# A change to a kernel

A Trainium2 kernel in raw Bass. Each change is traced through the code before it is run; then its result is given, and at the end why.

## The inputs

From the reference program:

~~~python
D_MODEL = 1024
BATCH = 1
SEQ = 256
DEPTH = 1
DEC_BATCH = 1
DEC_SEQ = 1024
PAST_LEN = 256
GRID_W = 64
N_HEADS = 8
HEAD_DIM = 64
V_DIM = 2 * HEAD_DIM
ATTN_WIDTH = N_HEADS * V_DIM
D_HYENA = D_MODEL // 2
HYENA_ORDER = 2
FILTER_EMB = 33
FILTER_HIDDEN = 64
D_FF = 4 * D_MODEL
ROPE_THETA = 10000.0
EPS = 1e-6
Q_BLOCK = 128
DECAY_TARGET = 1e-2
FAST_DECAY_PCT = 0.3
SLOW_DECAY_PCT = 1.5
Q_COLS = N_HEADS * 2 * HEAD_DIM
K_COLS = N_HEADS * 2 * HEAD_DIM
V_COLS = N_HEADS * V_DIM
HY_COLS = 3 * D_HYENA
GATE_COLS = 2 * D_MODEL
IN_COLS = Q_COLS + K_COLS + V_COLS + HY_COLS + GATE_COLS
SPLITS = (Q_COLS, Q_COLS + K_COLS, Q_COLS + K_COLS + V_COLS, Q_COLS + K_COLS + V_COLS + HY_COLS)
kernel_name = "diff_hyena_prefix_dit_step"
~~~

The reference program's inputs, by name, type and shape:

~~~text
x_prompt: float32 [1, 256, 1024]
x_sample: float32 [1, 1024, 1024]
cache_k: float32 [1, 1, 256, 8, 2, 64]
cache_v: float32 [1, 1, 256, 8, 128]
c: float32 [1, 1024]
c_ctx: float32 [1024]
w_ada: float32 [1, 1024, 6144]
b_ada: float32 [1, 6144]
norm1_g: float32 [1, 1024]
norm2_g: float32 [1, 1024]
w_in: float32 [1, 1024, 6656]
lam_q1: float32 [1, 64]
lam_k1: float32 [1, 64]
lam_q2: float32 [1, 64]
lam_k2: float32 [1, 64]
attn_subln_g: float32 [1, 128]
conv_w: float32 [1, 3, 1536]
conv_b: float32 [1, 1536]
filt_w1: float32 [1, 33, 64]
filt_b1: float32 [1, 64]
filt_w2: float32 [1, 64, 64]
filt_b2: float32 [1, 64]
filt_w3: float32 [1, 64, 2048]
filt_freq: float32 [1, 64]
hy_bias: float32 [1, 2, 512]
w_br_attn: float32 [1, 1024, 1024]
w_br_hy: float32 [1, 512, 1024]
w_out: float32 [1, 1024, 1024]
w_up: float32 [1, 1024, 4096]
w_down: float32 [1, 4096, 1024]
final_g: float32 [1024]
~~~

## The kernel

This version passes the check below. Parts that the changes do not touch are left out, as marked.

~~~python
from contextlib import ExitStack, contextmanager
import math
import numpy as np
import concourse.bass as bass
from concourse import mybir
F32 = mybir.dt.float32
F32R = mybir.dt.float32r
ALU = mybir.AluOpType
ACT = mybir.ActivationFunctionType
AX = mybir.AxisListType
P = 128
D = 1024
KD = D // P
CTX, LAT, PAST = 256, 1024, 256
# ... lines 15 to 18 left out
NC = len(CHUNKS)
BANKS = 2 * NC
HEADS, HD, VD = 8, 64, 128
CH = 512
CHT = CH // P
FF = 4 * D
EMB, HID = 33, 64
EPS = 1e-6
GRID_W = 64
Q_U, K_U, U_U, G_U = 8, 8, 12, 16
# ... lines 29 to 33 left out
class Room:
    def __init__(self, nc, name, ctx):
        self.nc, self.name, self.ctx, self.sems = nc, name, ctx, []
    def sb(self, name, shape, dt=F32):
        return self.ctx.enter_context(self.nc.sbuf_tensor(f"{self.name}_{name}", shape, dt))
    def bank(self, name):
        return self.ctx.enter_context(self.nc.psum_tensor(f"{self.name}_{name}", [P, 512], F32))
# ... lines 41 to 44 left out
    def sem(self, name):
        self.sems.append(self.nc.alloc_semaphore(name=f"{self.name}_{name}"))
        return self.sems[-1]
# ... lines 48 to 61 left out
def products(pe, out, w_hi, w_lo, x_hi, x_lo, first, last):
    pe.matmul(out, w_hi, x_hi, start=first, stop=False)
    pe.matmul(out, w_hi, x_lo, start=False, stop=False)
    return pe.matmul(out, w_lo, x_hi, start=False, stop=last)
N_QK = Q_U + K_U
QUARTERS = 4
NB = D // 512
# ... lines 69 to 75 left out
def stage_heads(nc, g, h_hi, h_lo):
# ... lines 77 to 80 left out
    with stage(nc, "hd") as st:
# ... lines 82 to 87 left out
        sin = [st.sb("qsin", [P, LAT]), st.sb("ksin", [P, LAT])]
# ... lines 89 to 93 left out
        bank = [st.bank(f"b{i}") for i in range(8)]
# ... lines 95 to 108 left out
        def _(sp):
            def load(j):
                if j >= 2:
                    sp.wait_ge(lo_done, j - 1)
                src = g.d["w_proj"][j // 2 + j % 2 * Q_U] if j < N_QK else g.d["w_v"][j - N_QK]
# ... lines 114 to 134 left out
            for n in range(N_QK):
# ... lines 136 to 144 left out
                for b in range(4):
                    dst, src = slice(32 * b, 32 * b + 32), slice(32 * (b ^ 1), 32 * (b ^ 1) + 32)
# ... lines 147 to 156 left out
            for x, (n, t) in enumerate(V_ORDER):
                sp.wait_ge(evac, QK_O + x + 1)
                cols = slice(n * 512, (n + 1) * 512)
                dst = g.v[t, :, cols]
# ... lines 161 to 258 left out
        def _(dve):
            def lower(n):
                dve.wait_ge(part_h, n + 1)
                dve.tensor_tensor(part_lo[:, 0:width(n)], qk[n % 2][:], part_hi[:, 0:width(n)], ALU.subtract
                                  ).then_inc(part_l, 1)
# ... lines 264 to 315 left out
def stage_attention(nc, g, h_hi, h_lo, l0_all):
    N = U_U + G_U
# ... lines 318 to 324 left out
    with stage(nc, "at") as st:
# ... lines 326 to 493 left out
        def _(act):
# ... lines 495 to 511 left out
            def weigh_middle(n):
# ... lines 513 to 517 left out
                for col, tok, m in AT:
                    ins = act.activation(acc[:, tok:tok + m], pad[n % 2][:, col:col + m], ACT.Identity,
                                         scale=cw[:, n, 1:2], bias=cw[:, n, 3:4])
# ... lines 521 to 561 left out
        def _(dve):
# ... lines 563 to 569 left out
            def combine(u):
# ... lines 571 to 575 left out
                dve.scalar_tensor_tensor(out=coef[:], in0=l0_all[:, u:u + 1], scalar=rl1[:], in1=g.neg_lam[:],
                                         op0=ALU.mult, op1=ALU.mult).then_inc(small, 1)
# ... lines 578 to 580 left out
                dve.scalar_tensor_tensor(out=a[:, 0:nk], in0=e[1][:, 0:nk], scalar=coef[:], in1=e[0][:, 0:nk],
                                         op0=ALU.mult, op1=ALU.add).then_inc(combined, 1)
            def weigh_left(n):
                dve.wait_ge(middle, n + 1)
                for col, tok, m in AT:
                    ins = dve.scalar_tensor_tensor(out=acc[:, tok:tok + m], in0=pad[n % 2][:, col - 1:col - 1 + m],
# ... lines 587 to 589 left out
            def weigh_right(n):
# ... lines 591 to 593 left out
                for col, tok, m in AT:
                    for at, to in ((0, slice(tok, tok + m // 2)),
                                   (m // 2, slice(tok + m - 1, tok + m // 2 - 1, -1))):
                        after = col + 1 + at
                        ins = dve.scalar_tensor_tensor(out=conv[:, to], in0=pad[n % 2][:, after:after + m // 2],
# ... lines 599 to 617 left out
def stage_attn_norm(nc, g, l0_all):
    N = HEADS * UNITS
# ... lines 620 to 622 left out
    with stage(nc, "an") as st:
        o_all = st.sb("o", [P, N, VD])
        o_in = [st.sem(f"o_in{h}") for h in range(HEADS)]
        sq = st.sb("sq", [P, 2, UNITS, VD])
        ss, e2, var, std, scale = (st.sb(n, [P, N]) for n in ("ss", "e2", "var", "std", "scale"))
        oT = st.sb("oT", [P, 2, T])
        banks = [st.bank(f"t{i}") for i in range(4)]
        squared, summed, small, stdd, scaled, turned, out = (
            st.sem(n) for n in ("squared", "summed", "small", "stdd", "scaled", "turned", "out"))
        stored = [st.sem(f"stored{s}") for s in range(2)]
        block = st.block()
        @block.sync
        def _(sp):
            for h in range(HEADS):
                sp.dma_start(o_all[:, h * UNITS:(h + 1) * UNITS], g.o[h]).then_inc(o_in[h], 16)
            for h in range(HEADS):
                sp.wait_ge(out, (h + 1) * HG)
                sp.dma_start(g.oT[h], oT[:, h % 2]).then_inc(stored[h % 2], 16)
            for s in range(2):
                sp.wait_ge(stored[s], 16 * HEADS // 2)
        @block.scalar
        def _(act):
# ... lines 645 to 651 left out
            for n in range(NG):
                h, u = divmod(n, HG)
                act.wait_ge(turned, n + 1)
                if h >= 2 and u == 0:
                    act.wait_ge(stored[h % 2], 16 * (h // 2))
                act.activation(oT[:, h % 2, u * G * P:(u + 1) * G * P], banks[n % 4][:, 0:G * P], ACT.Copy,
                               scale=g.subln[:]).then_inc(out, 1)
        @block.vector
        def _(dve):
            dve.tensor_tensor(e2[:], l0_all[:], l0_all[:], ALU.mult).then_inc(small, 1)
            for h in range(HEADS):
                dve.wait_ge(squared, h + 1)
                dve.tensor_reduce(ss[:, h * UNITS:(h + 1) * UNITS], sq[:, h % 2], AX.X, ALU.add).then_inc(summed, 1)
# ... lines 665 to 669 left out
            dve.reciprocal(scale[:], std[:]).then_inc(small, 1)
            dve.wait_ge(small, 3)
            for n in range(N):
                m = dve.tensor_scalar(o_all[:, n], o_all[:, n], scale[:, n:n + 1], VD ** 0.5, ALU.mult, ALU.mult)
                if n % G == G - 1:
                    m.then_inc(scaled, 1)
        @block.tensor
        def _(pe):
            for n in range(NG):
                pe.wait_ge(scaled, n + 1)
# ... lines 680 to 684 left out
LAT_FT, CTX_FT = LAT // P, CTX // P
FTILES = LAT_FT + CTX_FT
HALF_T = [LAT // 2 // P, CTX // 2 // P]
HT = sum(HALF_T)
KU = 4
TAB_SLOTS = 5
SPEC = 3
FILT_LAT_U, FILT_CTX_U = 2 * LAT_FT + 1, 2 * CTX_FT + 1
N_FILT_U = FILT_LAT_U + FILT_CTX_U
FWD_U = 2 * LAT_FT + 1
INV_U = 4 * HALF_T[0] + 1
TWO_PI_HI = 6.28125
TWO_PI_LO = 2 * math.pi - TWO_PI_HI
ROUND = 1.5 * 2.0 ** 23
# ... lines 699 to 718 stand in the diff
    PAIRS = HALF_T[0] + HALF_T[1]
    NL = 4 * HALF_T[0] + 1
    NX = 4 * HALF_T[1]
    SLOTS = [0]
    for p in range(PAIRS):
        SLOTS.append(SLOTS[-1] + (5 if p == 0 else 4))
    SPLITS = SLOTS[PAIRS]
    ITEMS = [("ada", n) for n in range(FIRST_ADA)] + [("x", k) for k in range(KD)] + [("h", k) for k in range(KD)]
    X_AT, H_AT = FIRST_ADA, FIRST_ADA + KD
    with stage(nc, "fd") as st:
# ... lines 729 to 732 left out
        OB = 4
        ob = [st.sb(f"ob{s}", [P, CH]) for s in range(OB)]
# ... lines 735 to 738 left out
        at = h_at + 2 * row
        w3_hi, w3_lo = (st.over(n, at + 2 * i * half, [P, 2, CH], F32R) for i, n in enumerate(("w3hi", "w3lo")))
        decay = st.over("decay", at + 4 * half, [P, 2 * HT, CH])
# ... lines 742 to 744 left out
        xc_lo = st.over("xclo", at + 14 * half, [P, NX, CH], F32R)
        diag = st.over("diag", at + (14 + NX) * half, [P, TT, P])
        emb = st.over("emb", x_at, [EMB, N])
        y, n_, h = (st.over(x, x_at + (i + 1) * row, [P, N]) for i, x in enumerate(("y", "n", "h")))
        w3_raw = st.over("w3raw", x_at + 4 * row, [P, 2, 2, CH])
        w3 = st.over("w3", x_at + 4 * row + 4 * half, [P, 2, CH])
        at = x_at + 4 * NL * CH
        w1, w2 = (st.over(n, at + 512 * i, [k, P]) for i, (n, k) in enumerate((("w1", EMB), ("w2", HID))))
# ... lines 753 to 759 stand in the diff
        a = st.sb("a", [P, KD, 2])
        tap_bank = [st.bank(f"tap{i}") for i in range(4)]
        bank = [st.bank(f"b{i}") for i in range(NB)]
        pm = st.bank("mod")[:, 0:FIRST_ADA * 2].rearrange("p (u s) -> p u s", s=2)
        lam_bank, sum_bank, spread_bank = tap_bank[3], bank[0], tap_bank[:NC]
        p_sum = sum_bank[:, 0:TT]
        (net_in, cond_in, w3_in, late_in, decay_in, cleared, made_const, sig, done, lam_mm, lam_e, w3s, net_mm, net_y,
# ... lines 767 to 781 stand in the diff
        def lo_of(x):
            return x_lo[:, x] if x < NL else xc_lo[:, x - NL]
        def slots_before(k):
            return k // PAIRS * SPLITS + SLOTS[k % PAIRS]
        def slots(p):
            if p < HALF_T[0]:
# ... lines 788 to 794 stand in the diff
            if c == 1:
                kind = 3 if even_tile(j) else 2
# ... lines 797 to 805 stand in the diff
        def _(sp):
            def load(i):
                if i >= STREAM:
                    kind, n = ITEMS[i - STREAM]
                    sp.wait_ge({"ada": ada_mm, "x": summed, "h": h_l}[kind], n + 1)
                kind, n = ITEMS[i]
                if kind == "ada":
                    dst, src = stream[i % STREAM][:, 0:D], g.d["w_ada"][n].rearrange("p k c -> p (k c)")
                else:
                    dst, src = stream[i % STREAM][:], g.d["xT"][n]
                sp.dma_start(dst, src).then_inc(stream_in[i % STREAM], 16)
            for dst, src in ((emb, g.d["emb"]), (w1, g.d["filt_w1"]), (vec, g.d["filt_vec"]), (w2, g.d["filt_w2"])):
                sp.dma_start(dst[:], src).then_inc(net_in, 16)
            for dst, src in ((raw, g.d["cond"]), (lam, g.d["lam"])):
                sp.dma_start(dst[:], src).then_inc(cond_in, 16)
            load(0)
            sp.dma_start(w3_raw[:], g.d["filt_w3"]).then_inc(w3_in, 16)
            load(1)
            sp.dma_start(decay[:], g.d["decay"]).then_inc(decay_in, 16)
            load(2)
# ... lines 826 to 843 stand in the diff
            pool.affine_select(out=g.ident[:], in_=g.ident[:], compare_op=ALU.not_equal, fill=1.0, base=0,
                               pattern=[[-1, P]], channel_multiplier=1).then_inc(made_const, 1)
            for o in range(2):
                for p in range(PAIRS):
                    if o == 0 and p == 1:
                        for m in range(TAB_SLOTS):
                            load_table(m)
                    for i, x in enumerate(slots(p)):
                        pool.wait_ge(split_hi, o * SPLITS + SLOTS[p] + i + 1)
                        pool.tensor_tensor(lo_of(x), eo[(o * PAIRS + p) % 2][:, i], hi_of(x), ALU.subtract
# ... lines 854 to 865 stand in the diff
            def modulation(count):
                for n in range(ada_at[0], ada_at[0] + count):
                    pe.wait_ge(*landed(n))
                    if n == 0:
                        pe.wait_ge(done, 1)
# ... lines 871 to 873 left out
                    mm.then_inc(ada_mm, 1)
                ada_at[0] += count
            def taps_of(o, p):
                k = o * PAIRS + p
                if k:
                    pe.wait_ge(mixed, k)
                for i in range(2):
                    tile = slice((2 * p + i) * P, (2 * p + i + 1) * P)
                    for f, w, start, stop in ((f_hi, w3_hi, True, False), (f_hi, w3_lo, False, False),
                                              (f_lo, w3_hi, False, True)):
                        for d in range(2):
                            rows = slice(HID * d, HID * d + HID)
                            mm = pe.matmul(tap_bank[2 * i + d][:], f[rows, tile], w[rows, o], start=start, stop=stop)
                            if i == 1 and stop:
                                mm.then_inc(taps, 1)
            def layer(n, i):
# ... lines 890 to 893 left out
                pe.matmul(bank[i][:, 0:m], w, x[:, at:at + m], start=True, stop=True).then_inc(net_mm, 1)
# ... lines 895 to 898 left out
            for i in range(NET):
                layer(0, i)
            modulation(1)
            for i in range(NET):
                layer(1, i)
# ... lines 904 to 910 stand in the diff
                    if o == 0:
                        pe.wait_ge(fs, 2 * (2 if p < PAIRS - 1 and p >= 2 else 1 if p < 2 else NET))
                    taps_of(o, p)
                    modulation(ADA_BY_PAIR[k])
                if o:
                    pe.wait_ge(diag_done, 1)
                    pe.wait_ge(mixed, 2 * PAIRS)
                    for c, (at, m) in enumerate(CHUNKS):
# ... lines 919 to 925 stand in the diff
                    pe.wait_ge(tab_in[m % TAB_SLOTS], 16 * (m // TAB_SLOTS + 1))
# ... lines 927 to 944 stand in the diff
                    mm.then_inc(token_sums, 1)
        @block.scalar
        def _(act):
            def split(o, p):
                k = o * PAIRS + p
                act.wait_ge(made, k + 1)
                for i, x in enumerate(slots(p)):
                    act.activation(hi_of(x), eo[k % 2][:, i], ACT.Copy).then_inc(split_hi, 1)
            def square(k):
# ... lines 954 to 965 stand in the diff
                if k == 0:
                    act.wait_ge(spec_mm, CTX_DONE)
                for s, (at, m) in enumerate(SEGS):
                    ins = act.activation(h_hi[:, k, at:at + m], stream[i % STREAM][:, at:at + m], ACT.Identity,
                                         bias=g.mod[:, k, s:s + 1])
# ... lines 971 to 975 left out
            for n in range(2):
                for i, (at, m) in enumerate(NET_CH):
                    act.wait_ge(net_y, n * NET + i + 1)
                    act.activation(h[:, at:at + m], y[:, at:at + m], ACT.Sin).then_inc(net_h, 1)
                    if n == 0 and i == 0:
                        act.wait_ge(w3s, 2)
                        act.activation(w3_hi[:], w3[:], ACT.Copy).then_inc(w3s, 1)
                    if n == 1:
                        act.wait_ge(net_h, NET + i + 1)
                        act.activation(f_hi[:, at:at + m], h[:, at:at + m], ACT.Copy).then_inc(fs, 1)
# ... lines 986 to 1006 stand in the diff
        def _(dve):
            steps = [0]
            def step(ins):
                ins.then_inc(step_done, 1)
                steps[0] += 1
                dve.wait_ge(step_done, steps[0])
# ... lines 1013 to 1017 left out
            def sine_argument(n, i):
                at, m = NET_CH[i]
                cols = slice(at, at + m)
                dve.wait_ge(net_mm, n * NET + i + 1)
# ... lines 1022 to 1031 left out
            def pair(o, p):
                k = o * PAIRS + p
                eo_k = eo[k % 2]
                if k >= 2:
                    dve.wait_ge(split_lo, slots_before(k - 1))
                dve.wait_ge(taps, 2 * k + 2)
                lat = p < HALF_T[0]
                dst = t if lat else eo_k
                for i in range(2):
                    for d in range(2):
                        ins = dve.tensor_tensor(dst[:, 2 * d + i], tap_bank[2 * i + d][:], decay[:, 2 * p + i], ALU.mult)
                ins.then_inc(mixed, 1)
                dve.wait_ge(mixed, k + 1)
                if lat:
                    for i in range(2):
                        dve.tensor_tensor(eo_k[:, 2 * i], t[:, 2 * i], t[:, 2 * i + 1], ALU.add)
                        ins = dve.tensor_tensor(eo_k[:, 2 * i + 1], t[:, 2 * i], t[:, 2 * i + 1], ALU.subtract)
                    step(ins)
                if p == 0:
                    step(dve.tensor_copy(eo_k[:, 4], eo_k[:, 0]))
                    step(dve.tensor_copy(eo_k[0:1, 4], eo_k[0:1, 1]))
                    step(dve.tensor_copy(eo_k[0:1, 1], t[0:1, 0]))
                    step(dve.tensor_copy(eo_k[0:1, 2], t[0:1, 3]))
                dve.sem_inc(made, 1)
            def sum_up(k):
                dve.wait_ge(squared, k + 1)
                sq = stream[(X_AT + k) % STREAM]
                if k == 0:
                    dve.tensor_copy(acc[:], sq[:]).then_inc(summed, 1)
# ... lines 1061 to 1066 stand in the diff
                for s, (at, m) in enumerate(SEGS):
                    x = stream[i % STREAM][:, at:at + m]
                    ins = dve.scalar_tensor_tensor(out=x, in0=x, scalar=a[:, k, s:s + 1], in1=acc[:, at:at + m],
                                                   op0=ALU.mult, op1=ALU.mult)
                ins.then_inc(xa_done, 1)
            def lower(k):
                i = H_AT + k
                dve.wait_ge(h_h, k + 1)
                for s, (at, m) in enumerate(SEGS):
                    ins = dve.scalar_tensor_tensor(out=h_lo[:, k, at:at + m], in0=stream[i % STREAM][:, at:at + m],
                                                   scalar=g.mod[:, k, s:s + 1], in1=h_hi[:, k, at:at + m], op0=ALU.add,
                                                   op1=ALU.subtract)
                ins.then_inc(h_l, 1)
# ... lines 1080 to 1089 left out
            dve.tensor_tensor(w3[0:HID], w3_raw[0:HID, 0], w3_raw[0:HID, 1], ALU.add).then_inc(w3s, 1)
            dve.tensor_tensor(w3[HID:P], w3_raw[HID:P, 0], w3_raw[HID:P, 1], ALU.subtract).then_inc(w3s, 1)
# ... lines 1092 to 1096 left out
            for i in range(NET):
                sine_argument(1, i)
                if i == 0:
                    dve.wait_ge(w3s, 3)
                    const(dve.tensor_tensor(w3_lo[:], w3[:], w3_hi[:], ALU.subtract))
                at, m = NET_CH[i]
                dve.wait_ge(fs, 2 * i + 1)
                dve.tensor_tensor(f_lo[:, at:at + m], h[:, at:at + m], f_hi[:, at:at + m], ALU.subtract
# ... lines 1105 to 1121 stand in the diff
                dve.reciprocal(rstd[:], std[:]).then_inc(rstd_done, 1)
                dve.wait_ge(rstd_done, 1)
                for tt in range(TT):
                    ins = dve.tensor_scalar(diag[:, tt], g.ident[:], rstd[:, tt:tt + 1], None, ALU.mult)
                ins.then_inc(diag_done, 1)
            dve.wait_ge(ada_mm, FIRST_ADA)
            dve.wait_ge(late_in, 16 * 6)
            for s in range(2):
                ins = dve.tensor_tensor(g.mod[:, 0:FIRST_ADA, s], pm[:, :, s], g.bada[:, 0:FIRST_ADA], ALU.add)
            ins.then_inc(mod_done, 1)
            dve.tensor_scalar(g.subln[:], g.subln[:], 1.0 - LAM_INIT, None, ALU.mult)
            dve.wait_ge(mod_done, 1)
            for s in range(2):
                ins = dve.scalar_tensor_tensor(out=a[:, :, s], in0=g.mod[:, KD:2 * KD, s], scalar=1.0, in1=g.n1[:],
                                               op0=ALU.add, op1=ALU.mult)
# ... lines 1137 to 1147 stand in the diff
    return slice(first + tile * P, first + (tile + 1) * P)
def folded_columns(mirror, tile):
    if not mirror:
        return stored_columns(mirror, tile)
    first, L, tile = (CTX, LAT, tile) if tile < HALF_T[0] else (0, CTX, tile - HALF_T[0])
    last = first + L - 1 - tile * P
    return slice(last, last - P if last >= P else None, -1)
def stage_turn(nc, g, z):
    with stage(nc, "tu") as st:
        conv = st.sb("conv", [P, 2 * CHT, T])
        x1 = st.sb("x1", [P, 2, HT, CH])
        bank = [st.bank(f"b{i}") for i in range(4)]
        turned, moved, x1_out = (st.sem(x) for x in ("turned", "moved", "x1_out"))
        conv_in = [st.sem(f"conv_in{s}") for s in range(2)]
# ... lines 1162 to 1172 left out
        def _(pe):
            for n, (src, tile, mirror) in enumerate(JOBS):
                if n % (2 * HT) == 0:
                    pe.wait_ge(conv_in[src], 16 * CHT)
# ... lines 1177 to 1183 left out
        def _(act):
            for n, (src, tile, mirror) in enumerate(JOBS):
                act.wait_ge(turned, n + 1)
                dst = x1[:, mirror, tile] if src else z[mirror][:, tile]
                act.activation(dst, bank[n % 4][:], ACT.Copy).then_inc(moved, 1)
# ... lines 1189 to 1213 left out
def stage_hyena(nc, g, z):
    with stage(nc, "hy") as st:
# ... lines 1216 to 1218 left out
        spec = [st.sb(f"spec{s}", [P, SPEC, CH]) for s in range(2)]
# ... lines 1220 to 1223 left out
        bank = [st.bank(f"b{i}") for i in range(8)]
        names = ("bias_in", "runs", "folded", "fold_hi", "fold_lo", "fwd_read", "g_ready", "g_hi", "g_lo", "biased",
                 "p_copied", "q_read", "zdone", "step")
        (bias_in, runs, folded, fold_hi, fold_lo, fwd_read, g_ready, g_hi, g_lo, biased, p_copied, q_read, zdone,
         step_sem) = (st.sem(x) for x in names)
        tab_in = [st.sem(f"tab_in{s}") for s in range(TAB_SLOTS)]
        spec_in = [st.sem(f"spec_in{s}") for s in range(2)]
        gate_in = [st.sem(f"gate_in{s}") for s in range(2)]
# ... lines 1232 to 1238 left out
        def _(pe):
            for o in range(2):
                for j in range(FTILES):
# ... lines 1242 to 1246 left out
                    for c in range(2):
# ... lines 1248 to 1254 left out
                        t_hi, t_lo = (tab[m % TAB_SLOTS][:, h] for h in range(2))
# ... lines 1256 to 1259 left out
                for i in range(HT):
# ... lines 1261 to 1263 left out
                    for q in range(2):
                        for half in range(2):
                            hi, lo = (gs_hi, gs_lo) if half else (gc_hi, gc_lo)
                            odd = half ^ q
# ... lines 1268 to 1274 left out
                            t_hi, t_lo = (tab[m % TAB_SLOTS][:, h] for h in range(2))
# ... lines 1276 to 1351 left out
        def _(dve):
            n_steps = [0]
            def step(ins):
# ... lines 1355 to 1378 left out
            for o in range(2):
                for j in range(FTILES):
                    n = o * FTILES + j
                    w, sp_, c, s = scr[n % 2], spec[n % 2], bank[2 * (n % 2)], bank[2 * (n % 2) + 1]
# ... lines 1383 to 1422 left out
def stage_hyena_out(nc, g, z):
    JOBS = [(m, tile) for tile in range(HT) for m in range(2)]
    with stage(nc, "ho") as st:
        x2 = st.sb("x2", [P, CHT, T])
        o = st.sb("o", [P, CHT, T])
        bank = [st.bank(f"b{i}") for i in range(4)]
        x_in, turned, gated, stored = (st.sem(x) for x in ("x_in", "turned", "gated", "stored"))
# ... lines 1430 to 1458 left out
def stage_merge(nc, g):
    K = HEADS + CHT
    with stage(nc, "mg") as st:
# ... lines 1462 to 1467 left out
        bank = [[st.bank(f"{x}{c}") for c in range(NC)] for x in "ah"]
        raw_in, gate_in, stored = ([st.sem(f"{n}{s}") for s in range(2)] for n in ("raw_in", "gate_in", "stored"))
        o_in = [st.sem(f"o_in{s}") for s in range(RAW)]
        hi_done, lo_done, o_h, o_l, sig, mm, gated, summed = (
            st.sem(x) for x in ("hi_done", "lo_done", "oh_h", "oh_l", "sig", "mm", "gated", "summed"))
# ... lines 1473 to 1553 left out
        def _(dve):
# ... lines 1555 to 1559 left out
            for n in range(KD):
                dve.wait_ge(sig, n + 1)
                for c, (at, m) in enumerate(CHUNKS):
                    dve.wait_ge(mm, n * NC + c + 1)
                    for h in range(2):
                        part = gate[n % 2][:, h, at:at + m]
# ... lines 1566 to 1568 left out
GEMM_BANKS = 4
# ... lines 1570 to 1589 left out
def stage_tail(nc, g):
# ... lines 1591 to 1594 left out
    for x, (kind, unit, _, _) in enumerate(JOBS):
# ... lines 1596 to 1602 left out
    with stage(nc, "tl") as st:
# ... lines 1604 to 1620 left out
        bank = [st.bank(f"b{i}") for i in range(GEMM_BANKS)]
# ... lines 1622 to 1625 left out
        x_in, hi_done, lo_done, m_h, m_l, mm, added, relu, squared, u_h, u_l, a_done = (st.sem(x) for x in (
            "x_in", "hi_done", "lo_done", "m_h", "m_l", "mm", "added", "relu", "squared", "u_h", "u_l", "a_done"))
        sq_done, summed, sums, var_done, std_done, rstd_done, diag_done, spread, xa_done, h_h, h_l, scaled, stored = (
# ... lines 1629 to 1659 left out
        def _(act):
# ... lines 1661 to 1670 left out
            def square(norm, q, n, cols):
                if q % SQ >= 2 or norm:
                    act.wait_ge(summed, q - 1)
                act.activation(sq[norm][:, q % 2, cols], x1[:, n, cols], ACT.Square).then_inc(sq_done, 1)
# ... lines 1675 to 1829 left out
        def _(dve):
            def add(x):
# ... lines 1832 to 1840 left out
            def sum_up(norm, q, cols, first):
                dve.wait_ge(sq_done, q + 1)
                if first:
                    dve.tensor_copy(acc[norm][:, cols], sq[norm][:, q % 2, cols]).then_inc(summed, 1)
                else:
                    dve.wait_ge(summed, q)
                    dve.tensor_tensor(acc[norm][:, cols], acc[norm][:, cols], sq[norm][:, q % 2, cols], ALU.add
                                      ).then_inc(summed, 1)
# ... lines 1849 to 1878 left out
            def finish(j, k):
# ... lines 1880 to 1883 left out
                dve.scalar_tensor_tensor(out=x1[:, k, at:at + m], in0=x1[:, k, at:at + m], scalar=g.fg[:, k:k + 1],
                                         in1=p_r[c][:, 0:m], op0=ALU.mult, op1=ALU.mult).then_inc(scaled, 1)
            for s in range(2):
                ins = dve.scalar_tensor_tensor(out=a[:, :, s], in0=g.mod[:, SCALE2:SCALE2 + KD, s], scalar=1.0,
                                               in1=g.n2[:], op0=ALU.add, op1=ALU.mult)
            ins.then_inc(a_done, 1)
            for k in range(KD):
                dve.wait_ge(m_h, k + 1)
                dve.tensor_tensor(lo[:, k], m_raw[k % RAW][:], hi[:, k], ALU.subtract).then_inc(m_l, 1)
            dve.wait_ge(x_in, 16)
            dve.wait_ge(a_done, 1)
# ... lines 1895 to 1950 left out
    g.spec = dram("s_spec", (2, FTILES, P, SPEC, CH))
# ... lines 1952 to 1973 left out
            z = [zs.sb(n, [P, HT, CH]) for n in ("F", "M")]
# ... lines 1975 to 1988 left out
    return np.ascontiguousarray(np.stack([u, d], axis=1)).reshape(-1, P, KD, P)
def head_order(w):
    return w.reshape(w.shape[:-1] + (-1, 2, 2, 16)).swapaxes(-3, -2).reshape(w.shape)
def rope_tables():
    n = HD // 4
    inv = np.float32(10000.0) ** (-np.arange(n, dtype=np.float32) / np.float32(n))
    pos = np.arange(LAT)
    ang = [(p.astype(np.float32)[None, :] * inv[:, None]).astype(np.float64) for p in (pos // GRID_W, pos % GRID_W)]
    both = np.concatenate(ang, axis=0)
    cos, sin = np.cos(both), np.sin(both)
    cos, sin = np.concatenate([cos] * 4), np.concatenate([-sin, sin, -sin, sin])
    q_cos = np.concatenate([np.ones((P, CTX)), cos], axis=1) * HD ** -0.5
# ... lines 2001 to 2014 stand in the diff
    b = a.view(np.uint32)
    return ((b + 0x7FF + ((b >> 12) & 1)) & np.uint32(0xFFFFF000)).view(np.float32)
def two_parts(a):
    a = np.ascontiguousarray(a, dtype=np.float32)
    hi = rounded(a)
    return np.ascontiguousarray(np.stack([hi, rounded(a - hi)], axis=2))
def twice(a, axis):
    return np.ascontiguousarray(np.concatenate([a, a], axis=axis))
def table_tiles(a):
    t = a.reshape(-1, P, P).transpose(1, 0, 2)
    return np.concatenate([t, np.zeros((P, KU - t.shape[1], P))], axis=1)
def filter_tables():
    out = []
# ... lines 2028 to 2042 stand in the diff
    def cs(L, times, freqs, sine):
        ang = math.pi * (times[:, None] + 0.5) * freqs[None, :] / L
        a = np.sin(ang) if sine else np.cos(ang)
        if sine and freqs[0] == 0:
            a[:, 0] = np.sin(math.pi * (times + 0.5))
        return a
    fl, fc = frequencies(LAT).astype(np.float64), frequencies(CTX).astype(np.float64)
# ... lines 2050 to 2053 left out
    for i in range(HALF_T[0]):
        for q in range(2):
            for sine in range(2):
                odd = sine ^ q
                out.append(table_tiles(cs(LAT, tl[i * P:(i + 1) * P], fl[half * odd:half * (odd + 1)], sine).T))
    out.append(np.stack([cs(CTX, tc, fc[P * (s ^ q):P * (s ^ q) + P], s).T for q in range(2) for s in range(2)],
                        axis=1))
    return np.stack(out).astype(np.float32)
def filter_rows():
    embs, decays = [], []
    bands = (EMB - 1) // 2
    deltas = np.linspace(math.log(1e-2) / 0.3, math.log(1e-2) / 1.5, CH, dtype=np.float32).astype(np.float64)
    for L in (LAT, CTX):
        k = filter_times(L)
        t = np.linspace(0.0, 1.0, L, dtype=np.float32).astype(np.float64)[k]
        w = (np.float32(2.0 * math.pi) * np.arange(L, dtype=np.float32) / np.float32(L)).astype(np.float64)[k]
        f = np.linspace(1e-4, bands - 1, bands, dtype=np.float32).astype(np.float64)
        embs.append(np.concatenate([t[None], np.cos(f[:, None] * w), -np.sin(f[:, None] * w)]))
        decays.append(np.exp(-t[:, None] * np.abs(deltas)))
# ... lines 2073 to 2081 stand in the diff
    q_end, k_end, v_end = D, 2 * D, 3 * D
    a = {
        "xT": np.ascontiguousarray(x.T).reshape(KD, P, T),
        "cond": np.ascontiguousarray(np.stack([i["c_ctx"], i["c"][0]]).reshape(2, KD, P).transpose(2, 1, 0)),
        "b_ada": tiles_T(i["b_ada"][0]), "n1": tiles_T(i["norm1_g"][0]), "n2": tiles_T(i["norm2_g"][0]),
# ... lines 2087 to 2127 left out
~~~

## The check

Each version is built for the chip and then run in the instruction-level simulator with its race detector on. The run must end, and the outputs must be finite and agree with the reference within bounds. A version can fail by a data race, a semaphore race, a deadlock, NaN or inf, wrong values, a read of memory that it has not written, or a refusal by the build. The simulator fills memory that was never written with NaN and refuses most reads of bytes that still belong to an earlier tile. The race detector takes semaphore waits and drains, with what follows from them, as order. Queue order serves between TensorE's matmuls and transposes, except in the row-tile case below; on another engine it does not order a compute instruction's write after an earlier compute instruction's read, whatever the distance. It also counts as data races, when nothing orders them, two engines on one PSUM bank and 32-partition quadrant, reads included; two matmuls from different row tiles of one tiling mode into one bank and quadrant; and two Pool instructions in which different Q7 cores both read or both write the same 16 partitions, the cores being counted from each operand's start partition. A wait on an engine's compute instruction covers its earlier compute instructions. Most reads of SBUF or PSUM bytes last written under another tensor's name are refused, padding included.

## Change 1, to the kernel above

~~~diff
--- before.py
+++ after.py
@@ -699,20 +699,30 @@
 PI_F = 3.1415925
 def even_tile(j):
     return j < LAT_FT // 2 if j < LAT_FT else j - LAT_FT < CTX_FT // 2
+def partner(j):
+    return j + 1 if j < LAT_FT // 2 else j + LAT_FT // 4
 def filter_units():
-    lat = [(j, c) for j in range(LAT_FT) for c in range(2)]
     ctx = [(LAT_FT + j, c) for j in range(CTX_FT) for c in range(2)]
-    return ctx + [(LAT_FT, 2)] + lat + [(0, 2)]
+    low = [j for j in range(LAT_FT) if j % 2 == 0 and j < LAT_FT // 2 or LAT_FT // 2 <= j < 3 * LAT_FT // 4]
+    return ctx + [(LAT_FT, 2), (1, 2)] + [(j, c) for j in low for c in range(2)]
+def filter_runs():
+    out = []
+    for u, (j, c) in enumerate(filter_units()):
+        out += [(u, "only")] if j >= LAT_FT or c == 2 else [(u, "odd"), (u, "even")]
+    return out
 STREAM = 3
 ADA_FIRST, ADA_BY_PAIR = 5, [3, 2, 2, 2, 2, 0, 0, 0, 0, 0]
-EARLY = {8: 0, 15: 1}
+EARLY = {6: 0, 9: 1}
 NET_CH = [(0, 512), (512, 512), (1024, 256)]
 def stage_head(nc, g, h_hi, h_lo, h_at):
     LAM_INIT = 0.8 - 0.6 * math.exp(0.0)
     NB = 3
-    UN = filter_units()
-    M = len(UN)
-    CTX_DONE = M + FILT_CTX_U
+    UN, RUNS_OF = filter_units(), filter_runs()
+    M, R = len(UN), len(RUNS_OF)
+    CTX_DONE = R + FILT_CTX_U
+    RUN_AT = [x for x, (_, part) in enumerate(RUNS_OF) if part != "even"] + [R]
+    EVENS = [sum(part == "even" for _, part in RUNS_OF[:x]) for x in range(R + 1)]
+    BY_SP = 2 * R - 6
     N = CTX + LAT
     NET = len(NET_CH)
     assert ADA_FIRST + sum(ADA_BY_PAIR) == FIRST_ADA
@@ -753,7 +763,7 @@
         lam = st.over("lam", at + 1024, [1, 4 * HD])
         lam_b, lam_p = st.over("lamb", at + 2048, [P, 2 * HD]), st.over("lamp", at + 2560, [P, 2, HD])
         vec = st.sb("vec", [P, 3])
-        wf = st.sb("wf", [P, FTILES])
+        wf = st.sb("wf", [P, 2 * FTILES])
         raw, sg = st.sb("cond", [P, KD, 2]), st.sb("sg", [P, KD, 2])
         lam_s, lam_x = st.sb("lams", [P, 2]), st.sb("lamx", [P, 2])
         var, std, rstd = (st.sb(x, [P, TT]) for x in ("var", "std", "rstd"))
@@ -767,15 +777,15 @@
          net_h, fs) = (st.sem(x) for x in (
             "net_in", "cond_in", "w3_in", "late_in", "decay_in", "cleared", "made_const", "sig", "done", "lam_mm", "lam_e",
             "w3s", "net_mm", "net_y", "net_h", "fs"))
-        (taps, mixed, split_hi, split_lo, spec_mm, scaled, step_done, made, ada_mm, mod_done, a_done) = (
-            st.sem(x) for x in ("taps", "mixed", "split_hi", "split_lo", "spec_mm", "scaled", "step_done", "made",
-                                "ada_mm", "mod_done", "a_done"))
+        (taps, mixed, split_hi, split_lo, spec_mm, scaled, crossed, step_done, made, ada_mm, mod_done, a_done, nothing) = (
+            st.sem(x) for x in ("taps", "mixed", "split_hi", "split_lo", "spec_mm", "scaled", "crossed", "step_done",
+                                "made", "ada_mm", "mod_done", "a_done", "nothing"))
         (squared, summed, token_sums, var_done, std_done, rstd_done, diag_done, spread, r_done, xa_done, h_h, h_l) = (
             st.sem(x) for x in ("squared", "summed", "token_sums", "var_done", "std_done", "rstd_done", "diag_done",
                                 "spread", "r_done", "xa_done", "h_h", "h_l"))
         stream_in = [st.sem(f"stream_in{s}") for s in range(STREAM)]
         tab_in = [st.sem(f"tab_in{s}") for s in range(TAB_SLOTS)]
-        stored = [st.sem(f"stored{s}") for s in range(OB)]
+        stored, stored_late = ([st.sem(f"{x}{s}") for s in range(OB)] for x in ("stored", "late"))
         block = st.block()
         def hi_of(x):
             return x_hi[:, x] if x < NL else xc_hi[:, x - NL]
@@ -788,7 +798,8 @@
                 base = [p, HALF_T[0] + p, 2 * HALF_T[0] + p, 3 * HALF_T[0] + p]
                 return base + ([4 * HALF_T[0]] if p == 0 else [])
             return [NL + k for k in range(4)]
-        def operands(j, c):
+        def operands(u):
+            j, c = UN[u]
             H = HALF_T[0]
             if j >= LAT_FT:
                 return [NL + 0, NL + 1] if c != 1 else [NL + 2, NL + 3]
@@ -797,9 +808,48 @@
             else:
                 kind = 0 if even_tile(j) else 1
             out = [kind * H + k for k in range(H)]
-            if c != 1 and LAT_FT // 4 <= j < LAT_FT // 2:
+            if c == 0 and j == LAT_FT // 4:
                 out[0] = 4 * H
-            return out
+            return out[:H // 2] if c == 2 else out
+        def unit_end(m):
+            return m // M * R + RUN_AT[m % M + 1]
+        def evens(x):
+            return x // R * EVENS[R] + EVENS[x % R]
+        def weight_of(x):
+            j, c = UN[RUNS_OF[x % R][0]]
+            return partner(j) if j < LAT_FT and c == 1 else j
+        def evacuated(eng, x):
+            if RUNS_OF[x % R][1] == "even":
+                eng.wait_ge(crossed, evens(x) + 1)
+            else:
+                eng.wait_ge(scaled, x - evens(x) + 1)
+        def stores(x):
+            o, (u, part) = x // R, RUNS_OF[x % R]
+            j, c = UN[u]
+            rest = slice(1, P)
+            out, sp_ = ob[x % OB], g.spec[o]
+            if (j, c) == (0, 0):
+                if part == "odd":
+                    return [(sp_[0, 0:1, 2, :], out[0:1]), (sp_[1, rest, 0, :], out[rest])]
+                return [(sp_[0, :, 0, :], out[:]), (sp_[0, rest, 2, :], out[rest])]
+            if (j, c) == (1, 2):
+                return [(sp_[1, 0:1, 0, :], out[0:1])]
+            if (j, c) == (0, 1) and part == "even":
+                return [(sp_[0, rest, 1, :], out[rest])]
+            return [(sp_[partner(j) if part == "odd" else j, :, c, :], out[:])]
+        def sent(x):
+            return (stored if x < BY_SP else stored_late)[x % OB]
+        def stored_by(x):
+            first = x % OB if x < BY_SP else BY_SP + (x - BY_SP) % OB
+            return sent(x), 16 * sum(len(stores(y)) for y in range(first, x + 1, OB))
+        def store(eng, x):
+            u, part = RUNS_OF[x % R]
+            if part == "odd":
+                evacuated(eng, x + 1)
+            else:
+                evacuated(eng, x)
+            for dst, src in stores(x):
+                eng.dma_start(dst, src).then_inc(sent(x), 16)
         def landed(i):
             return stream_in[i % STREAM], 16 * (i // STREAM + 1)
         @block.sync
@@ -826,18 +876,21 @@
             for dst, src in ((g.bada, g.d["b_ada"]), (g.n1, g.d["n1"]), (g.n2, g.d["n2"]), (g.fg, g.d["fg"]),
                              (g.subln, g.d["subln"]), (wf, g.d["wf"])):
                 sp.dma_start(dst[:], src).then_inc(late_in, 16)
+            for o in range(2):
+                sp.dma_start(g.spec[o, 0, 0:1, 1, :], g.d["none"]).then_inc(nothing, 16)
             for i in range(STREAM, len(ITEMS)):
                 load(i)
+            for x in range(BY_SP, 2 * R):
+                store(sp, x)
+            for x in range(BY_SP - OB, 2 * R):
+                sp.wait_ge(*stored_by(x))
+            sp.wait_ge(nothing, 32)
         @block.gpsimd
         def _(pool):
             def load_table(m):
-                used = slice(0, len(operands(*UN[m % M])))
+                used = slice(0, len(operands(m % M)))
                 pool.dma_start(tab[m % TAB_SLOTS][:, :, used], g.d["filt_tab"][m % M][:, :, used]
                                ).then_inc(tab_in[m % TAB_SLOTS], 16)
-            def store(m):
-                pool.wait_ge(scaled, m + 1)
-                o, (j, c) = m // M, UN[m % M]
-                pool.dma_start(g.spec[o, j, :, c, :], ob[m % OB][:]).then_inc(stored[m % OB], 16)
             pool.memset(g.ident[:], 0.0).then_inc(cleared, 1)
             pool.memset(g.ones[:], 1.0).then_inc(made_const, 1)
             pool.wait_ge(cleared, 1)
@@ -854,12 +907,12 @@
                                            ).then_inc(split_lo, 1)
                 for u in range(M):
                     m = o * M + u
-                    pool.wait_ge(spec_mm, m + 1)
                     if m + TAB_SLOTS < 2 * M:
+                        pool.wait_ge(spec_mm, unit_end(m))
                         load_table(m + TAB_SLOTS)
-                    store(m)
-            for s in range(OB):
-                pool.wait_ge(stored[s], 16 * (2 * M // OB))
+                    for x in range(o * R + RUN_AT[u], o * R + RUN_AT[u + 1]):
+                        if x < BY_SP:
+                            store(pool, x)
         @block.tensor
         def _(pe):
             ada_at = [0]
@@ -904,7 +957,7 @@
                 modulation(1)
             modulation(ADA_FIRST - 1 - NET)
             for o in range(2):
-                for p in range(len(EARLY) if o else 0, PAIRS):
+                for p in range(PAIRS if o == 0 else 0):
                     k = o * PAIRS + p
                     if k == 0:
                         pe.wait_ge(done, 6)
@@ -919,7 +972,7 @@
                         mm = pe.matmul(spread_bank[c][:, 0:m], g.ones[:], diag[:, at // P:(at + m) // P, :], start=True,
                                        stop=True)
                     mm.then_inc(spread, 1)
-                for u, (j, c) in enumerate(UN):
+                for u in range(M):
                     m = o * M + u
                     if o == 0 and u in EARLY:
                         taps_of(1, EARLY[u])
@@ -927,18 +980,25 @@
                     t_hi, t_lo = (tab[m % TAB_SLOTS][:, i] for i in range(2))
                     if u == 0:
                         pe.wait_ge(split_lo, (o + 1) * SPLITS)
-                    if m >= NB:
-                        pe.wait_ge(scaled, m - NB + 1)
                     if o and u == 0:
                         pe.wait_ge(var_done, 1)
-                    ops = operands(j, c)
-                    for k, x in enumerate(ops):
-                        mm = products(pe, bank[m % NB][:], t_hi[:, k], t_lo[:, k], hi_of(x), lo_of(x), k == 0,
-                                      k == len(ops) - 1)
-                    mm.then_inc(spec_mm, 1)
+                    ops = list(enumerate(operands(u)))
+                    parts = [ops] if RUN_AT[u + 1] - RUN_AT[u] == 1 else [ops[2:], ops[:2]]
+                    for i, part in enumerate(parts):
+                        x = o * R + RUN_AT[u] + i
+                        if x >= NB:
+                            evacuated(pe, x - NB)
+                        for k, tile in part:
+                            mm = products(pe, bank[x % NB][:], t_hi[:, k], t_lo[:, k], hi_of(tile), lo_of(tile),
+                                          k == part[0][0], k == part[-1][0])
+                        mm.then_inc(spec_mm, 1)
                 if o == 0:
+                    for p in range(len(EARLY), PAIRS):
+                        taps_of(1, p)
                     pe.wait_ge(summed, KD)
-                    pe.wait_ge(scaled, M)
+                    evacuated(pe, R - 1)
+                    evacuated(pe, R - 2)
+                    evacuated(pe, R - 3)
                     for tt in range(TT):
                         mm = pe.matmul(p_sum[:, tt:tt + 1], acc[:, tt * P:(tt + 1) * P], g.ones[:, 0:1], start=True,
                                        stop=True)
@@ -954,12 +1014,12 @@
                 i = X_AT + k
                 act.wait_ge(*landed(i))
                 act.activation(stream[i % STREAM][:], stream[i % STREAM][:], ACT.Square).then_inc(squared, 1)
-            def scale(m):
-                act.wait_ge(spec_mm, m + 1)
-                if m >= OB:
-                    act.wait_ge(stored[m % OB], 16 * (m // OB))
-                j = UN[m % M][0]
-                act.activation(ob[m % OB][:], bank[m % NB][:], ACT.Copy, scale=wf[:, j:j + 1]).then_inc(scaled, 1)
+            def scale(x):
+                act.wait_ge(spec_mm, x + 1)
+                if x >= OB:
+                    act.wait_ge(*stored_by(x - OB))
+                w = weight_of(x)
+                act.activation(ob[x % OB][:], bank[x % NB][:], ACT.Copy, scale=wf[:, w:w + 1]).then_inc(scaled, 1)
             def shift(k):
                 i = H_AT + k
                 act.wait_ge(xa_done, k + 1)
@@ -986,21 +1046,24 @@
             act.wait_ge(late_in, 16 * 6)
             for p in range(PAIRS):
                 split(0, p)
-            for u in range(M):
-                scale(u)
-                if u % 2 and u // 2 < KD:
-                    square(u // 2)
+            for x in range(R):
+                if RUNS_OF[x][1] != "even":
+                    scale(x)
+                if x % 2 and x // 2 < KD:
+                    square(x // 2)
+            act.wait_ge(spec_mm, R)
+            for p in range(PAIRS):
+                split(1, p)
             act.wait_ge(var_done, 1)
             act.activation(std[:], var[:], ACT.Sqrt).then_inc(std_done, 1)
-            for p in range(PAIRS):
-                split(1, p)
             act.wait_ge(spread, 1)
             for c, (at, m) in enumerate(CHUNKS):
                 ins = act.activation(acc[:, at:at + m], spread_bank[c][:, 0:m], ACT.Copy)
             ins.then_inc(r_done, 1)
-            for u in range(M):
-                scale(M + u)
-                k, odd = divmod(u - FILT_CTX_U, 2)
+            for x in range(R):
+                if RUNS_OF[x][1] != "even":
+                    scale(R + x)
+                k, odd = divmod(x - FILT_CTX_U, 2)
                 if odd == 0 and 0 <= k < KD:
                     shift(k)
         @block.vector
@@ -1061,6 +1124,20 @@
                 else:
                     dve.wait_ge(summed, k)
                     dve.tensor_tensor(acc[:], acc[:], sq[:], ALU.add).then_inc(summed, 1)
+            def cross(x):
+                u = RUNS_OF[x % R][0]
+                j, c = UN[u]
+                high = ob[(x - 1) % OB]
+                dve.wait_ge(spec_mm, x + 1)
+                dve.wait_ge(scaled, x - evens(x))
+                if x >= OB:
+                    dve.wait_ge(*stored_by(x - OB))
+                w = weight_of(x)
+                dve.scalar_tensor_tensor(out=ob[x % OB][:], in0=bank[x % NB][:], scalar=wf[:, w:w + 1], in1=high[:],
+                                         op0=ALU.mult, op1=ALU.add)
+                w, op = (w, ALU.subtract) if c == 0 else (FTILES + w, ALU.add)
+                dve.scalar_tensor_tensor(out=high[:], in0=bank[x % NB][:], scalar=wf[:, w:w + 1], in1=high[:],
+                                         op0=ALU.mult, op1=op).then_inc(crossed, 1)
             def multiply(k):
                 i = H_AT + k
                 dve.wait_ge(*landed(i))
@@ -1105,17 +1182,22 @@
                                   ).then_inc(fs, 1)
             dve.wait_ge(decay_in, 16)
             for o in range(2):
-                for p in range(len(EARLY) if o else 0, PAIRS):
-                    if o == 0 and p == 0:
-                        dve.wait_ge(fs, 2 * NET)
-                    pair(o, p)
                 if o:
                     break
-                for u in range(M):
-                    if u in EARLY:
+                for p in range(PAIRS):
+                    if p == 0:
+                        dve.wait_ge(fs, 2 * NET)
+                    pair(0, p)
+                for x in range(R):
+                    u = RUNS_OF[x][0]
+                    if u in EARLY and RUN_AT[u] == x:
                         pair(1, EARLY[u])
-                    if u % 2 and u // 2 < KD:
-                        sum_up(u // 2)
+                    if RUNS_OF[x][1] == "even":
+                        cross(x)
+                    if x % 2 and x // 2 < KD:
+                        sum_up(x // 2)
+                for p in range(len(EARLY), PAIRS):
+                    pair(1, p)
                 dve.wait_ge(token_sums, 1)
                 dve.tensor_scalar(var[:], p_sum[:], 1.0 / D, EPS, ALU.mult, ALU.add).then_inc(var_done, 1)
                 dve.wait_ge(std_done, 1)
@@ -1137,11 +1219,15 @@
             ins.then_inc(a_done, 1)
             dve.wait_ge(a_done, 1)
             dve.wait_ge(r_done, 1)
-            for k in range(KD + 1):
-                if k < KD:
-                    multiply(k)
-                if k:
-                    lower(k - 1)
+            multiply(0)
+            for x in range(R):
+                if RUNS_OF[x][1] == "even":
+                    cross(R + x)
+                k, odd = divmod(x - FILT_CTX_U, 2)
+                if odd == 0 and 0 <= k < KD:
+                    if k + 1 < KD:
+                        multiply(k + 1)
+                    lower(k)
 def stored_columns(mirror, tile):
     first, L, tile = (CTX, LAT, tile) if tile < HALF_T[0] else (0, CTX, tile - HALF_T[0])
     first += mirror * (L // 2)
@@ -2001,14 +2087,17 @@
     t = {"q_cos": q_cos, "q_sin": sin * HD ** -0.5, "k_cos": cos, "k_sin": sin}
     return {n: a.astype(np.float32) for n, a in t.items()}
 def frequencies(L):
-    even = np.arange(0, L, 2)
-    if L // 4 >= P:
-        even = np.concatenate([even[::2], even[1::2]])
-    return np.concatenate([even, np.arange(1, L, 2)])
+    if L == CTX:
+        return np.concatenate([np.arange(0, L, 2), np.arange(1, L, 2)])
+    low = [np.arange(at, L // 2, step) for at, step in ((0, 4), (2, 4), (1, 2))]
+    high = [L - f for f in low]
+    high[0][0] = L // 2
+    return np.concatenate([f for both in zip(low, high) for f in both])
 def filter_times(L):
     if L == CTX:
         return np.arange(L)
-    F, M = np.arange(L // 2), L - np.arange(L // 2)
+    F = np.concatenate([np.arange(0, L // 2, 2), np.arange(1, L // 2, 2)])
+    M = L - F
     M[0] = L // 2
     return np.stack([F.reshape(-1, P), M.reshape(-1, P)], axis=1).reshape(-1)
 def rounded(a):
@@ -2028,15 +2117,18 @@
     for j, c in filter_units():
         L, jj = (LAT, j) if j < LAT_FT else (CTX, j - LAT_FT)
         f = frequencies(L)[jj * P:(jj + 1) * P].astype(np.float64)
-        t = np.arange(L // 2 if L == LAT else L, dtype=np.float64)
+        t = filter_times(L).reshape(-1, 2, P)[:, 0].reshape(-1) if L == LAT else np.arange(L)
+        t = t.astype(np.float64)
         ang = math.pi * t[:, None] * f[None, :] / L
         a = np.sin(ang) if c == 1 else np.cos(ang)
-        if L == LAT and even_tile(j) and c != 1:
-            a[0] = 1.0
         if L == LAT and not even_tile(j) and c == 1:
             a[0] = np.sin(math.pi * f / 2)
-        if c == 2:
+        if L == CTX and c == 2:
             a[:, 0] = np.where(t % 2 == 0, 1.0, -1.0)
+        if L == LAT and j == 0 and c == 1:
+            a[:, 0] = np.sin(math.pi * t / 2)
+        if L == LAT and c == 2:
+            a = a[:L // 4]
         out.append(table_tiles(a))
     return np.stack(out).astype(np.float32)
 def hyena_tables():
@@ -2073,9 +2165,11 @@
     wf = np.concatenate([np.full((P, LAT_FT), 1.0 / LAT), np.full((P, CTX_FT), 1.0 / CTX)], axis=1)
     wf[0, 0] *= 0.5
     wf[0, LAT_FT] *= 0.5
+    wf = np.concatenate([wf, -wf], axis=1)
     decay = np.concatenate(decays).reshape(-1, P, CH).transpose(1, 0, 2)
     return {n: np.ascontiguousarray(a, dtype=np.float32)
-            for n, a in (("emb", np.concatenate(embs, axis=1)), ("decay", decay), ("wf", wf))}
+            for n, a in (("emb", np.concatenate(embs, axis=1)), ("decay", decay), ("wf", wf),
+                         ("none", np.zeros((1, CH))))}
 def lay_out(i):
     x = np.concatenate([i["x_prompt"][0], i["x_sample"][0]], axis=0)
     w_in = i["w_in"][0]
~~~

### Trace

1. Hunks in order.
- `partner`, `filter_units`, `filter_runs`, `EARLY`, `RUN_AT`, `EVENS`, `BY_SP`: new unit list and split runs.
- `wf` widens to 20 columns. New semaphores are `crossed`, `nothing` and `late{s}`.
- `operands` takes a unit index, and new helpers cover evacuation and stores.
- SP gains the `none` DMAs, six late stores and the final waits.
- Pool: `unit_end` wait, stores by run.
- PE: each LAT unit becomes an odd-time and an even-time run, `bank[x % NB]`. Taps (1,2..4) move after the o=0 runs.
- ACT: `scale(x)` skips even runs, and `split(1, p)` moves before the Sqrt.
- DVE: `cross(x)` writes `ob[x % OB]` and `ob[(x - 1) % OB]`. Pairs are reordered, and multiply/lower are interleaved.
- Host: `frequencies`, `filter_times`, `filter_tables`, `wf`, `none`.

2. Constants. LAT_FT=8, CTX_FT=2, `low`=[0,2,4,5]. The units are (8,0),(8,1),(9,0),(9,1),(8,2),(1,2), then eight LAT units, so M=14. Runs: 6 + 16 = 22 = R. RUN_AT = 0..5, 6, 8, ..., 20, 22. CTX_DONE = 27 and BY_SP = 38. OB=4, NB=3.

3. Are the folded values right? LAT frequency tiles are 0,4,..508; 512,1020,..; 2,6,..; 1022,..; then odds 1..511 in tiles 4 and 5, with mirrors in 6 and 7. `partner` gives 1, 3, 6, 7, which agrees. Cosine at L-f is (-1)^t times cosine at f, so high = Ev - Od. Sine gives high = Od - Ev. `cross` forms Ev·w + Od·w, then Ev·w - Od·w for c=0, and uses the negated column `FTILES + w` with add for c=1. Both match. Times are evens then odds, so `ops[:2]` are even times and `ops[2:]` odd.

4. Special rows. Tile 2 takes slot 16, whose row 0 is F0-M0, right for f%4==2. Run (0,0) high row 0 is the Nyquist value with half weight, sent to `sp_[0, 0:1, 2, :]`. Run (0,1) has `a[:, 0] = np.sin(math.pi * t / 2)`, zero at even times, so its high row 0 is the sine at 512, with full weight from `partner`. Unit (1,2) supplies the cosine at 512. Zero goes to `g.spec[o, 0, 0:1, 1, :]` from `none`. Every row that was formerly stored in components 0 and 1 has one writer. The values hold.

5. Table and PSUM waits. Pool's load of unit m+5 follows `unit_end(m)`: 1 for m=0, 8 for m=6, 22 for m=13, 44 for m=27 if it were reached. PE run 9 waits `evacuated(pe, 6)`: scaled >= 7, the seventh ACT scale. Run 10 waits for crossed >= 1. At the o=0 end, `evacuated` of 21, 20 and 19 asks crossed 8, scaled 14 and crossed 7, so `p_sum` in bank 0 is free. Run 24 reuses bank 0 after `var_done`. No bank is shared at once.

6. Can it deadlock? DVE pair(1,2), k=7, waits for split_lo >= 21+5 = 26. That needs ACT split(1,0), which needs spec_mm 22, and Pool past its o=0 stores, which need crossed 8. DVE gives that in its x loop before pair(1,2). PE taps (1,2) wait for mixed 7, given by pair(1,1) at x=12. ACT's Sqrt now follows the splits, whose `made` count 10 comes before DVE's token_sums wait. No cycle there.

7. The second half. SP reaches store 38 only after loading H7, which waits for h_l 5. `lower(4)` runs at local x=13, i.e. run 35. Cross(39) needs stored_by(35), a Pool store. Scale(42) needs stored_by(38), by then open to SP. shift(0) waits for spec_mm 27, so the context operands under h_lo are already read. This closes too.

8. Store semaphores. `stored_by(x)` sums all DMAs of one slot up to x, and the next store into that slot follows a write to `ob` that waited for that full sum. Late stores use another set. A wait at the full count cannot be filled by later increments. For an odd run, `store` waits for the following even run, so it cannot send the half-formed high tile.

9. x_hi is overwritten by split(1,0) only after `act.wait_ge(spec_mm, R)`, and x_lo by Pool after split_hi. eo reuse at k=5, 6, 7 waits for 17, 21 and 26, covering k=3, 4 and 5. Ordered.

10. Now the pair inside `cross`. Take x=7: `high = ob[(x - 1) % OB]` is ob[2], the output is ob[3], the bank is 1. Waits: spec_mm >= 8, scaled >= 7, stored_by(3). ACT's write of ob[2] is ordered before the read. The first instruction is `dve.scalar_tensor_tensor(out=ob[x % OB][:], in0=bank[x % NB][:], ... in1=high[:]`, with no increment. The second is `dve.scalar_tensor_tensor(out=high[:], ...).then_inc(crossed, 1)`. Between them stands only the Python line that sets `w, op`.

11. Is the second's write of ob[2] ordered after the first's read of ob[2]? Both are Vector instructions in one queue, and the check does not take queue order there as ordering a write after an earlier read. No wait or drain lies between: the three waits all precede the first instruction, and `crossed` fires after the second. The Trainium skill's Vector page describes a pipeline flush between Vector instructions but says it does not make a same-engine read-after-write safe; whatever the chip does here, the detector asks for a wait or drain. By contrast, `pair` wraps its copies in `step(...)`, including the one that reads `eo_k[0:1, 1]` before that row is rewritten.

12. Could anything else order them? The second's in-place use of `high` is one instruction with identical patterns, so it is sound by itself. The first's write to ob[3] is not read by the second, so there is no dependence through it either. The unordered read and write of ob[x-1] recur in all 16 crosses, over the full 512 columns and 128 partitions.

13. Legality of `cross`: one PSUM tensor input, one SBUF tensor, and a [P,1] pointer in SBUF, fp32 output to SBUF. That is allowed. `wf` grows by 40 bytes per partition, trivial.

14. Weighing. Values, counts, bank reuse and progress close on the printed lines. The write of `high` after its read on the Vector engine has no order the detector accepts, and it is met on every schedule, first at run 7. The numbers would probably be right, but the forecast is a reported data race on `ob`.

Verdict before the run: it fails with a data race (chance of passing: 6 in 100).

### Result

The version passed the check. It also gave the right result on a Trainium2 chip.

## Why change 1 passed

A near version failed with a data race:

~~~text
RaceCondition: Single-core race (core 0)
WRITE(fd_xhi) without proper synchronization with prior op READ(fd_xhi) which is PE instruction #348, but this WRITE is only synchronized with PE instructions through #345.
Prior Instruction I-808 :  PE Matmult out=[dt.float32@fd_b0_set:[[512, 128], [1, 512]]] in=[dt.float32r@fd_xhi_set+4096:[[8704, 128], [1, 512]], dt.float32r@fd_tab3_set+512:[[1024, 128], [1, 128]]] start_tensor_calc=False stop_tensor_calc=False tile_size=(128, 128) tile_position=(0, 0) 
[cut]
~~~

From that version to this one:

~~~diff
--- before.py
+++ after.py
@@ -786,5 +786,5 @@
         stream_in = [st.sem(f"stream_in{s}") for s in range(STREAM)]
         tab_in = [st.sem(f"tab_in{s}") for s in range(TAB_SLOTS)]
-        stored = [st.sem(f"stored{s}") for s in range(OB)]
+        stored, stored_late = ([st.sem(f"{x}{s}") for s in range(OB)] for x in ("stored", "late"))
         block = st.block()
         def hi_of(x):
@@ -838,6 +838,9 @@
                 return [(sp_[0, rest, 1, :], out[rest])]
             return [(sp_[partner(j) if part == "odd" else j, :, c, :], out[:])]
+        def sent(x):
+            return (stored if x < BY_SP else stored_late)[x % OB]
         def stored_by(x):
-            return stored[x % OB], 16 * sum(len(stores(y)) for y in range(x % OB, x + 1, OB))
+            first = x % OB if x < BY_SP else BY_SP + (x - BY_SP) % OB
+            return sent(x), 16 * sum(len(stores(y)) for y in range(first, x + 1, OB))
         def store(eng, x):
             u, part = RUNS_OF[x % R]
@@ -847,5 +850,5 @@
                 evacuated(eng, x)
             for dst, src in stores(x):
-                eng.dma_start(dst, src).then_inc(stored[x % OB], 16)
+                eng.dma_start(dst, src).then_inc(sent(x), 16)
         def landed(i):
             return stream_in[i % STREAM], 16 * (i // STREAM + 1)
@@ -880,5 +883,5 @@
             for x in range(BY_SP, 2 * R):
                 store(sp, x)
-            for x in range(2 * R - OB, 2 * R):
+            for x in range(BY_SP - OB, 2 * R):
                 sp.wait_ge(*stored_by(x))
             sp.wait_ge(nothing, 32)
@@ -1049,4 +1052,5 @@
                 if x % 2 and x // 2 < KD:
                     square(x // 2)
+            act.wait_ge(spec_mm, R)
             for p in range(PAIRS):
                 split(1, p)
~~~

The easiest place to break is the rewrite of `x_hi` for order 1. ACT's last `scale` in order 0 is run 20. Run 21 is "even", so `cross` evacuates it and ACT would have seen only `spec_mm` 21. `split(1, 0)` waits only for `made`, which does not cover run 21. The added `act.wait_ge(spec_mm, R)` demands 22, so every order-0 matmul is finished before `hi_of(x)` is written.

The near version lacked that line, and its message fits. Run 21 is unit 13: bank 21 % 3 = 0 (`fd_b0`), table slot 13 % 5 = 3 (`fd_tab3`). The read at offset 4096 of an 8704-wide row is slot 8, which `split(1, 0)` rewrites. The offset 512 in the table is its low half, so #348 is the third product of run 21, likely after #345 ended run 20. The writer is not printed; `split` on ACT is the likely one.

In `cross`, the second instruction reads and rewrites `high` after the first read it, with no wait between. The simulator accepted this and the chip result was right. Likely the detector compares a write with the latest read, here the instruction's own; no message confirms that. The stated check rule would suggest a report.

The trace in hindsight. Step 11 went wrong: "the detector asks for a wait or drain". It carried the check's sentence about queue order over to two adjacent Vector instructions where the second also reads the same `high[:]` in place, and steps 12 and 14 made that certain "on every schedule". The second's `in1=high[:]` was printed. Step 12 noticed it but judged it only as an instruction by itself. The printed check text does not give that exception, so the low chance was defensible but the certainty was not.

The Vector page's warning cited there concerns a read after a write; this is a write after a read, which that warning does not decide.

Step 9 did name the line that really mattered, `act.wait_ge(spec_mm, R)`, but passed over why ACT's own scales stop at run 20. The recounted run, bank, semaphore and slot numbers in steps 2, 5, 6 and 7 hold.

To carry over. When part of a sequence of evacuations moves to another engine, check that the engine which later overwrites the matmul operands still waits for the last run, not only for the last one it evacuates itself. Do not call an in-place write after a neighbouring Vector read a certain race when the writer reads those same bytes.
